# A change to a kernel

A Trainium2 kernel in Tile. Each change is traced through the code before it is run; then its result is given, and at the end why.

## The inputs

From the reference program:

~~~python
D_MODEL = 1024
BATCH = 1
SEQ = 512
DEPTH = 2
CHUNK = 64
N_MIXERS = 2
N_SB_LAYERS = (DEPTH + 1) // 2
N_TM_LAYERS = DEPTH // 2
SB_HEADS = 16
SB_HEAD_DIM = D_MODEL // SB_HEADS
SB_QBLOCK = 128
TM_CHUNK = 128
TM_GROUPS = 8
TM_GROUP_DIM = D_MODEL // TM_GROUPS
D_FF = -(-8 * D_MODEL // (3 * 256)) * 256
EPS = 1e-6
kernel_name = "hybrid_stickbreak_tokenmlp_swiglu"
_drawn_inputs = setup_inputs
def setup_inputs(seed: int = 0) -> dict:
    key = jax.random.key(seed)
    ks = jax.random.split(key, 24)
    D = D_MODEL
    def nrm(k, shape, s):
        return jax.random.normal(k, shape, jnp.float32) * s
    return {
        "x": nrm(ks[0], (BATCH, SEQ, D), 1.0),
        "c": nrm(ks[1], (BATCH, D), 1.0),
        "mix_ada_w": nrm(ks[2], (DEPTH, D, 3 * D), 0.5 * D ** -0.5),
        "mix_ada_b": nrm(ks[3], (DEPTH, 3 * D), 0.02),
        "mix_pre_g": 1.0 + nrm(ks[4], (DEPTH, D), 0.02),
        "mix_post_g": 1.0 + nrm(ks[5], (DEPTH, D), 0.02),
        "sb_w_qkv": nrm(ks[6], (N_SB_LAYERS, D, 3 * D), D ** -0.5),
        "sb_w_o": nrm(ks[7], (N_SB_LAYERS, D, D), D ** -0.5),
        "tm_w_in": nrm(ks[8], (N_TM_LAYERS, D, 2 * D), D ** -0.5),
        "tm_ln_g": 1.0 + nrm(ks[9], (N_TM_LAYERS, D), 0.02),
        "tm_w_s": nrm(ks[10], (N_TM_LAYERS, TM_GROUPS, TM_CHUNK, TM_CHUNK), TM_CHUNK ** -0.5),
        "tm_b_s": 1.0 + nrm(ks[11], (N_TM_LAYERS, TM_GROUPS, TM_CHUNK), 0.02),
        "tm_w_out": nrm(ks[12], (N_TM_LAYERS, D, D), D ** -0.5),
        "ffn_ada_w": nrm(ks[13], (DEPTH, D, 3 * D), 0.5 * D ** -0.5),
        "ffn_ada_b": nrm(ks[14], (DEPTH, 3 * D), 0.02),
        "ffn_pre_g": 1.0 + nrm(ks[15], (DEPTH, D), 0.02),
        "ffn_post_g": 1.0 + nrm(ks[16], (DEPTH, D), 0.02),
        "ffn_w_gate": nrm(ks[17], (DEPTH, D, D_FF), D ** -0.5),
        "ffn_w_up": nrm(ks[18], (DEPTH, D, D_FF), D ** -0.5),
        "ffn_w_down": nrm(ks[19], (DEPTH, D_FF, D), D_FF ** -0.5),
    }
def setup_inputs(seed=0):
    import zlib
    import numpy as np
    out = dict(_drawn_inputs(seed))
    spreads = {}
    factors = {'mix_pre_g': 5.84,
     'mix_post_g': 6.536,
     'tm_ln_g': 59.49,
     'tm_b_s': 52.241,
     'ffn_pre_g': 5.039,
     'ffn_post_g': 22.288}
    for name, (base, spread) in spreads.items():
        noise = np.random.default_rng([zlib.crc32(name.encode()), seed]).standard_normal(out[name].shape)
        drawn = base * np.exp(spread * noise) if base else spread * noise
        out[name] = __import__('jax').numpy.asarray(drawn.astype(out[name].dtype))
    for name, factor in factors.items():
        out[name] = (out[name] * factor).astype(out[name].dtype)
    return out
~~~

## The kernel

This version passes the check below. Parts that the changes do not touch are left out, as marked.

~~~python
from contextlib import ExitStack
import numpy as np
import concourse.bass as bass
import concourse.tile as tile
from concourse import mybir
from concourse._compat import with_exitstack
F32 = mybir.dt.float32
F32R = mybir.dt.float32r
AF = mybir.ActivationFunctionType
ALU = mybir.AluOpType
P = 128
T = 512
NT = T // P
D = 1024
KD = D // P
DFF = 2816
KF = DFF // P
# ... lines 18 to 20 left out
def trunk(ctx: ExitStack, tc: tile.TileContext, A: dict, out: bass.AP):
    nc = tc.nc
    consts = ctx.enter_context(tc.tile_pool(name="consts", bufs=1))
    wraw = ctx.enter_context(tc.tile_pool(name="wraw", bufs=2))
    wpool = ctx.enter_context(tc.tile_pool(name="wpool", bufs=5))
    adas = ctx.enter_context(tc.tile_pool(name="adas", bufs=1))
    npool = ctx.enter_context(tc.tile_pool(name="npool", bufs=2))
    small = ctx.enter_context(tc.tile_pool(name="small", bufs=4))
    s4 = ctx.enter_context(tc.tile_pool(name="s4", bufs=28))
    dram = ctx.enter_context(tc.tile_pool(name="dram", bufs=1, space=bass.MemoryType.DRAM))
    psum = ctx.enter_context(tc.tile_pool(name="psum", bufs=1, space=bass.MemoryType.PSUM))
    uid = [0]
    last_sqrt = [None]
    last_act = [None]
    def nm(s):
        uid[0] += 1
        return f"{s}_{uid[0]}"
    def slot(dt, name, a=2, b=512):
# ... lines 39 to 45 stand in the diff
            self.engine, self.prev, self.chain = engine, None, False
        def __getattr__(self, name):
            f = getattr(self.engine, name)
            def call(*a, **k):
                b = f(*a, **k)
                if self.chain and self.prev is not None:
                    order(b, self.prev)
# ... lines 53 to 59 stand in the diff
        pe["prev"] = b
    def order(b, before):
        tc.add_manual_dep(
            b.ins, before.ins.name,
# ... lines 64 to 66 left out
    def mm(o, l, r, start, stop, after=None):
        b = nc.tensor.matmul(o, l, r, start=start, stop=stop, skip_group_check=True)
        pe_op(b)
        if after is not None:
            order(b, after)
    last_tp = [None]
    def transpose(o, i):
        last_tp[0] = nc.tensor.transpose(o, i, ident)
        pe_op(last_tp[0])
    def mm3(o, lh, ll, rh, rl, start, stop):
# ... lines 77 to 84 stand in the diff
        else:
            act.activation(hi, src, AF.Copy)
        dve.tensor_tensor(lo, src, hi.bitcast(F32), ALU.subtract)
    stream = []
    got = []
# ... lines 90 to 92 left out
    raws = []
    def wload():
        src, a, b, key = stream[len(raws)]
        if src is None:
            raws.append(block_loads(key[1]))
            return
        raw = wraw.tile([P, a, b], F32, tag="raw", name=nm("raw"))
        load(raw[:], src)
        raws.append(raw)
    def wemit():
        n = len(got)
        src, a, b, key = stream[n]
# ... lines 105 to 111 left out
        raw = raws[n]
# ... lines 113 to 117 left out
    def wtile(a, b):
        turn[0] = (turn[0] + 1) % sum(c for _, c in wpools)
        pool = wpools[0][0] if turn[0] < wpools[0][1] else wpools[1][0]
        return (
            pool.tile([P, a, b], F32R, tag="wh", name=nm("wh")),
            pool.tile([P, a, b], F32R, tag="wl", name=nm("wl")),
        )
    def block_loads(idx):
        x = wraw.tile([P, KD, P], F32, tag="raw", name=nm("rawx"))
        y = fwork["raw"].tile([P, KD, P], F32, tag="raw2", name=nm("rawy"))
# ... lines 128 to 130 left out
    def blocks(xr, yr):
# ... lines 132 to 136 left out
        f13 = fp.tile([P, KD, P], F32, tag="f13", name=nm("f13"))
# ... lines 138 to 150 left out
        def half(t, i):
# ... lines 152 to 156 left out
    taken = [0]
    def wget(src, look=3):
        n = taken[0]
        taken[0] += 1
        while len(got) < min(n + 1 + look, len(stream)):
            wemit()
        assert stream[n][3] == src, (stream[n][3], src)
        return got[n]
    def wadd(key, a, b, *idx):
        ap = A[key]
# ... lines 167 to 176 stand in the diff
    for i in range(1, NPAIR):
        wadd("wqk", 8, P, i, 0)
        wadd("wqk", 8, P, i, 1)
    for k in range(KD):
        wadd("wo", 1, D, k)
    for l in range(2):
        for f in range(NH):
            wadd("wgu", 8, P, l, f, 0)
# ... lines 185 to 192 stand in the diff
            for hf in range(2):
                for j in range(4):
                    wadd("win_v", 2, 512, hf, j)
            for m in range(NU, KD):
                wadd("win_u", 8, P, m)
            for k in range(KD):
# ... lines 199 to 245 stand in the diff
            ]
            self.gen = self.run()
            self.todo = [(s, part, k) for _, _, s, part in self.parts for k in range(KD)]
            self.raws = []
# ... lines 250 to 263 stand in the diff
                        load(raw, A["ada"][s, part, k])
                        yield
                    else:
                        self.ahead(1 + (k + 1 < KD or name != self.parts[-1][0]))
                        raw = self.raws.pop(0)
                    ada_stt(acc, raw, k)
                    if not self.slots:
                        yield
            for name, at, s, part in self.parts:
                acc = ada[name, at]
# ... lines 274 to 277 left out
                for b in range(2):
                    c = slice(b * 512, (b + 1) * 512)
                    h = adas.tile([P, 512], F32R, tag="acch", name=nm("acch"))
                    l = adas.tile([P, 512], F32R, tag="accl", name=nm("accl"))
# ... lines 282 to 284 left out
                    ps = self.bank()
# ... lines 286 to 293 left out
        def step(self, n=1):
            while n and next(self.gen, self) is not self:
                n -= 1
            return n
    def rms(part, first=None):
        bias = epsb
        if first is not None:
            bias = small.tile([P, 1], F32, tag="ss", name=nm("ss"))
            dve.tensor_scalar(bias[:], first, 1.0 / D, EPS, ALU.mult, ALU.add)
        sd = small.tile([P, 1], F32, tag="sd", name=nm("sd"))
        last_sqrt[0] = act.activation(sd[:], part, AF.Sqrt, bias=bias[:], scale=1.0 / D)
        r = small.tile([P, 1], F32, tag="r", name=nm("r"))
        return sd, r
# ... lines 307 to 310 left out
    def hTk(hT, k, lo, n):
        h, l = hT[k // 2]
        return h[:, k % 2, lo : lo + n], l[:, k % 2, lo : lo + n]
# ... lines 314 to 318 left out
        halves = [slice(0, 512), slice(512, D)]
        sq = [small.tile([P, 1], F32, tag=f"sq{hf}", name=nm("sq")) for hf in range(2)]
        t = npool.tile([P, D], F32, tag="n", name=nm("t"))
        for hf, c in enumerate(halves):
# ... lines 323 to 325 left out
            dve.tensor_tensor(t[:, c], y[hf][:], ada["G", s][:, c], ALU.mult)
# ... lines 327 to 336 left out
        sx = small.tile([P, 1], F32, tag="sx", name=nm("sx"))
        act.activation(junk[:], x[:], AF.Square, accum_out=sx[:])
        sd, r1 = rms(sx[:])
        dve.tensor_tensor(t[:], x[:], ada["A", s], ALU.mult)
# ... lines 341 to 380 left out
    def x_load(tt):
        t = slot(F32, "x", 1, D)[:, 0, :]
        load(t, xd[tt][:] if tt in xd else A["x"][tt * P : (tt + 1) * P, :])
        return t
    def out_proj(s, nk, get_act, wkey, J, bg, hT, nxt=(), pre=None, S=None, steps=0, bg2=None):
        last = 0 if steps else 3
# ... lines 387 to 389 left out
        def step(k, tt, a, w, halves=(0, 1)):
            for hf in halves:
                if k == 0 or k == mid and tt == last:
                    y[tt][hf] = bank("y", "p" if tt == last else "b")
                mm3(
                    y[tt][hf][:],
                    a[0][:, tt * P : (tt + 1) * P], a[1][:, tt * P : (tt + 1) * P],
                    w[0][:, 0, hf * 512 : (hf + 1) * 512],
                    w[1][:, 0, hf * 512 : (hf + 1) * 512],
                    k == 0 or k == mid and tt == last, k == nk - 1 or k + 1 == mid and tt == last,
                )
# ... lines 401 to 420 left out
        tail = [
# ... lines 422 to 425 left out
        xs = {tt: x_load(tt) for tt in range(2)}
        xin = xs.get
        for tt in range(NT):
# ... lines 429 to 439 left out
        for n, tt in enumerate((2, 3)):
# ... lines 441 to 443 left out
        if nxt:
            evacs.append(nxt[2]())
            with tc.issue_after(last_sqrt[0].ins):
                for f in evacs:
                    f()
        if hT is not None:
            for f in late:
                f()
# ... lines 452 to 569 stand in the diff
    o8 = []
    with tc.tile_pool(name="att", bufs=1) as att, tc.tile_pool(name="att2", bufs=6) as att2:
        qk = {}
        own = [slice(0, 64), slice(64, P)]
        qlow = att.tile([P, 2, 2, T], F32R, name="qlow")
        for h in range(2):
            nc.gpsimd.memset(qlow[own[1 - h], :, h, :].bitcast(F32), 0.0)
        def evac_q(i, pq):
            q = slot(F32R, "q")
            for h in range(2):
                act.activation(q[own[h], h, :], pq[own[h], :], AF.Copy, scale=0.125)
            for h in range(2):
                dve.scalar_tensor_tensor(
                    qlow[own[h], i % 2, h, :], pq[own[h], :], 0.125,
# ... lines 584 to 590 stand in the diff
            for h in range(2):
                act.activation(kt[own[h], h, :], pk[own[h], :], AF.Copy)
            for h in range(2):
                dve.tensor_tensor(
                    kt[own[1 - h], h, :], pk[own[h], :], kt[own[h], h, :].bitcast(F32),
                    ALU.subtract,
                )
            qk[i].append(kt)
        early = {"y": {3: [None, None], 2: [None, None]}, "w": []}
        def filler():
            for i in range(1, NPAIR):
                for e, evac in enumerate((evac_q, evac_k)):
                    pb = bank("pqk", "p")
# ... lines 604 to 611 left out
            for tt, y in early["y"].items():
                tok = slice(tt * P, (tt + 1) * P)
                for k, w in enumerate(early["w"]):
                    for hf in range(2):
                        if k == 0:
                            y[hf] = bank("y", "p" if tt == 3 else "b")
                        c = slice(hf * 512, (hf + 1) * 512)
                        mm3(
                            y[hf][:], o8[k][:, 0, tok], o8[k][:, 1, tok],
                            w[0][:, 0, c], w[1][:, 0, c], k == 0, False,
                        )
                        yield
# ... lines 624 to 644 stand in the diff
            vhf = i // 4
            def layout(js):
                offs, N = {}, 0
                for j in js:
                    offs[j] = N
                    N += T - P * j
                return offs, N
            def scores(js):
                q, kt = qk[i]
                offs, N = layout(js)
                for h in range(2):
                    for j in js:
                        o, n = offs[j], T - P * j
                        js_ = slice(j * P, (j + 1) * P)
                        mm(
                            zb[h][:, o : o + n], q[:, h, js_], kt[:, h, j * P : T],
                            j == js[0], False,
                        )
                        mm(
                            zb[h][:, o : o + n], qlow[:, i % 2, h, js_], kt[:, h, j * P : T],
                            False, True,
# ... lines 666 to 688 stand in the diff
                n = 0
                for jj, js in blocks:
                    for j in js:
                        g, o = weights[j]
                        o += (jj - j) * P
# ... lines 694 to 700 stand in the diff
                    n = 0
                    for jj, js in blocks:
                        w = len(js) * P
                        for h in range(2):
                            mm(
                                av[own[h], js[0] * P : js[0] * P + w],
                                V[vhf][jj // 2][:, jj % 2, vc][:, own[h]],
                                turned[blocks, h][:, n : n + w],
                                blocks is LATE and n == 0, blocks is EARLY[1] and jj == 3,
                            )
                        n += w
            def finish():
                o = slot(F32R, "o")
# ... lines 714 to 727 stand in the diff
        cur = attend(0)
        for k in range(KD):
            if k % 2 == 0:
                wv = wget(("wv", 1, k // 2))
# ... lines 732 to 747 stand in the diff
            if more:
                cur = attend(i + 1)
            F = iter(zip(FILLS[i], SUMS[i]))
            def rest():
                n, sums = next(F)
                fill(n)
                bg.step(sums)
            for group, js in zip((LATE, *EARLY), (B31, B2, B0)):
# ... lines 756 to 758 left out
                if more:
                    cur[0](js)
                rest()
# ... lines 762 to 771 stand in the diff
        t = slot(F32R, "as")
        split(t[:, 0, :], t[:, 1, :], src)
        return t[:, 0, :], t[:, 1, :]
    jpool = ctx.enter_context(tc.tile_pool(name="jpool", bufs=1))
    junk = jpool.tile([P, D], F32, name="junk")
    fpool = ctx.enter_context(tc.tile_pool(name="fpool", bufs=2))
    fwork["pool"] = fpool
    class Ffn:
        def __init__(self, s, li, hT, S):
            self.s, self.li, self.hT, self.S = s, li, hT, S
            self.act = []
            self.ws = {}
# ... lines 784 to 787 left out
        def unit(self, f, lo, n, look=3):
# ... lines 789 to 806 left out
        def seven(self, f):
            W = wget(("blocks", (self.li, f - NH)), 1)
            R1, R2, R3 = [bank(n)[:, :256] for n in ("r1", "r2", "r3")]
            S = {n: (lambda k, t=self.S[n]: (t[0][:, k, :], t[1][:, k, :])) for n in "1234"}
# ... lines 811 to 820 left out
            lo, hi = slice(0, 256), slice(256, T)
            s1, u1, s5 = [e[:, i, :] for i in range(3)]
# ... lines 823 to 844 left out
        def run(self, bg0, bg, bg2, steps, nhT, nxt, nS=None):
            for f in range(NH):
                self.unit(f, 256, 256)()
            for f in range(NH, KF):
                self.seven(f)()
# ... lines 850 to 859 stand in the diff
        for k in range(KD):
            for c in range(0, n, 256):
                h, l = hB(hT, k, lo + c, 256)
                mm3(
# ... lines 864 to 881 left out
    def gmlp(bg, hT, nhT, nS, nxt):
        wsr = wraw.tile([P, KD, P], F32, tag="raw", name="wsr")
# ... lines 884 to 901 left out
        vb = [bank("v") for _ in range(NT)]
        for k in range(KD):
            if k % 2 == 0:
                wv = wget(("win_v", 0, k // 2))
# ... lines 906 to 908 left out
        for tt in range(NT):
            v_gelu(vb, tt, 0)
        vb = [bank("v") for _ in range(NT)]
# ... lines 912 to 918 left out
        tail = [wget(("win_v", 1, j)) for j in (2, 3)]
        st = small.tile([P, NT, 2, 6], F32, tag="bns", bufs=1, name=nm("bns"))
        mv = small.tile([P, NT, 2], F32, tag="mv", bufs=1, name=nm("mv"))
        for tt in range(NT):
# ... lines 923 to 928 left out
        sd = small.tile([P, NT], F32, tag="sd4", bufs=1, name=nm("sd4"))
# ... lines 930 to 932 left out
        for tt in range(NT):
# ... lines 934 to 959 left out
        def part(k):
# ... lines 961 to 994 left out
def _layout(i):
# ... lines 996 to 999 left out
    def blocks(a, b):
        return (
            np.concatenate([a[:, :, :4], b[:, :, 4:]], 2),
            np.concatenate([a[:, :, 4:], b[:, :, :4]], 2),
        )
    def slabs(w):
        return w.reshape(-1, P, 1, w.shape[1])
    def vhalf(w):
# ... lines 1008 to 1014 stand in the diff
    a["wo"] = slabs(i["sb_w_o"][0])
    gu = [(fout(i["ffn_w_gate"][l]), fout(i["ffn_w_up"][l])) for l in range(2)]
    a["wgu"] = np.stack([np.stack([g[:3], u[:3]], 1) for g, u in gu])
    a["wx"], a["wy"] = [np.stack(t) for t in zip(*[blocks(g[3:], u[3:]) for g, u in gu])]
    a["wdown"] = np.stack([slabs(i["ffn_w_down"][l]) for l in range(2)])
    a["win_u"] = fout(i["tm_w_in"][0][:, :D])
    a["win_v"] = vhalf(i["tm_w_in"][0][:, D:])
    a["wout"] = slabs(i["tm_w_out"][0])
    a["ws"] = i["tm_w_s"][0][:, ::-1, ::-1].transpose(2, 0, 1)
    a["bs"] = i["tm_b_s"][0][:, ::-1].reshape(1, D)
    ada, adab = [], []
    for l in range(2):
        for n in ("mix", "ffn"):
            w, b = i[n + "_ada_w"][l], i[n + "_ada_b"][l]
            ada.append(w.reshape(KD, P, 3, D).transpose(2, 0, 1, 3))
# ... lines 1030 to 1062 stand in the diff
    from concourse.bass_utils import run_bass_kernel_spmd
    i = {k: np.asarray(v) for k, v in inputs.items()}
    nc = bacc.Bacc("TRN2", target_bir_lowering=False, num_devices=1, dynamic_dma_scratch_size=1024)
    arrays, aps = {}, {}
    for k, v in _layout(i).items():
        arrays["in_" + k] = v
        aps[k] = nc.dram_tensor("in_" + k, v.shape, mybir.dt.from_np(v.dtype), kind="ExternalInput").ap()
# ... lines 1070 to 1074 left out
~~~

## The check

Each version is built for the chip and then run in the instruction-level simulator with its race detector on. The run must end, and the outputs must be finite and agree with the reference within bounds. A version can fail by a data race, a semaphore race, a deadlock, NaN or inf, wrong values, a read of memory that it has not written, or a refusal by the build. The simulator fills memory that was never written with NaN and refuses most reads of bytes that still belong to an earlier tile. Tile gives a tile its slot at its first write; tiles of one tag take their slots in the order in which the code first writes them, while other ready work may be reordered; a deadlock over slots is found when the kernel is built.

## Change 1, to the kernel above

~~~diff
--- before.py
+++ after.py
@@ -39,7 +39,6 @@
         return s4.tile([P, a, b], dt, tag="s4", name=nm(name))
     def bank(name, tag="b"):
         return psum.tile([P, 512], F32, tag=tag, bufs=6 if tag == "b" else 2, name=nm(name))
-    act = nc.scalar
     pe = {"prev": None, "chain": False}
     class Written:
         def __init__(self, engine):
@@ -53,7 +52,7 @@
                 self.prev = b
                 return b
             return call
-    dve = Written(nc.vector)
+    dve, act = Written(nc.vector), Written(nc.scalar)
     def pe_op(b):
         if pe["chain"] and pe["prev"] is not None:
             order(b, pe["prev"])
@@ -77,8 +76,8 @@
         mm(o, lh, rh, start, False)
         mm(o, lh, rl, False, False)
         mm(o, ll, rh, False, stop)
-    def load(dst, src):
-        nc.sync.dma_start(out=dst, in_=src)
+    def load(dst, src, queue=nc.sync):
+        queue.dma_start(out=dst, in_=src)
     def split(hi, lo, src, hi_dve=False):
         if hi_dve:
             dve.tensor_copy(hi, src)
@@ -167,10 +166,18 @@
         stream.append((ap[idx], a, b, (key,) + idx))
     NH = 3
     NU = 5
+    LAST = (
+        [("o", 0), ("o", 1), ("s", 2), ("o", 3), ("s", 4), ("o", 5), ("s", 6), ("o", 7), ("s", 8),
+         ("o", 9), ("o", 10)],
+        [("m", 2), ("o", 0), ("x", 2), ("s", 4), ("o", 1), ("s", 6), ("o", 3), ("s", 8), ("o", 5),
+         ("o", 7), ("o", 9), ("o", 10)],
+    )
+    NLAST = 3
     wadd("wv", 2, 512, 0, 0)
     wadd("wqk", 8, P, 0, 0)
+    wadd("wv", 2, 512, 0, 1)
     wadd("wqk", 8, P, 0, 1)
-    for j in range(1, 4):
+    for j in range(2, 4):
         wadd("wv", 2, 512, 0, j)
     for j in range(4):
         wadd("wv", 2, 512, 1, j)
@@ -185,8 +192,17 @@
             wadd("wgu", 8, P, l, f, 1)
         for f in range(NH, KF):
             stream.append((None, 0, 0, ("blocks", (l, f - NH))))
-        for f in range(KF):
-            wadd("wdown", 1, D, l, f)
+        if l == 0:
+            for f in range(KF):
+                wadd("wdown", 1, D, l, f)
+        else:
+            for half, items in enumerate(LAST):
+                for kind, j in items:
+                    if kind != "x":
+                        stream.append((
+                            A["wdown"][l, 2 * j : 2 * j + 2, :, 0, half * 512 : (half + 1) * 512]
+                            .rearrange("f p c -> p f c"), 2, 512, ("half", half, j),
+                        ))
         if l == 0:
             for m in range(NU):
                 wadd("win_u", 8, P, m)
@@ -199,47 +215,48 @@
                 wadd("wout", 1, D, k)
     st0 = tc.tile_pool(name="st0", bufs=1)
     stp = st0.__enter__()
-    def ada0_raw(b, q):
-        nk, n = (4, 256) if b < 2 else (2, 512)
-        raw = stp.tile([P, nk, n], F32, tag="ra", bufs=8, name=nm("ada0"))
-        load(raw[:], A["ada0s"][b, q] if b < 2 else A["ada0p"][b - 2, q])
+    def ada0_raw(k):
+        raw = stp.tile([P, 2, D + 2], F32, tag="ra", bufs=4, name=nm("ada0"))
+        if k:
+            load(raw[:], A["ada0w"][k])
+        else:
+            for i in range(2):
+                load(raw[:, i, :], A["ada0w"][k, :, i])
         return raw
-    cT = consts.tile([P, KD], F32, name="cT")
-    load(cT[:], A["c"])
-    x0, a0 = [], []
-    for tt in range(NT):
-        xt = slot(F32, "x0", 1, 1024)
-        load(xt[:, 0, :], A["x"][tt * P : (tt + 1) * P, :])
-        x0.append(xt[:, 0, :])
-        if tt == 0:
-            identt = consts.tile([P, P], F32, name="identt")
-            load(identt[:], A["consts"][:, 0, :])
-            cols = consts.tile([P, 4, KD], F32, name="cols")
-            load(cols[:], A["cols"])
-        elif tt == 3:
-            a0.extend(ada0_raw(0, q) for q in range(2))
+    pack = consts.tile([P, KD + P + 2 * KD], F32, name="pack")
+    load(pack[:], A["pack"])
+    cT, ident = pack[:, :KD], pack[:, KD : KD + P]
+    cols = pack[:, KD + P :].rearrange("p (a b) -> p a b", a=2)
+    x0 = [slot(F32, "x0", 1, 1024)[:, 0, :] for _ in range(NT)]
+    for tt, xt in enumerate(x0):
+        load(xt, A["x"][tt * P : (tt + 1) * P, :])
+    ra = {0: ada0_raw(0)}
     wload()
-    a1 = [ada0_raw(1, q) for q in range(2)]
+    ra[1] = ada0_raw(1)
     wload()
-    ident = identt[:]
+    ra[2] = ada0_raw(2)
+    raws.append(stp.tile([P, 2, 512], F32, name="rawv"))
+    load(raws[2][:], stream[2][0])
+    ra[3] = ada0_raw(3)
     ones_r = consts.tile([P, P], F32R, name="ones")[:]
+    scr = stp.tile([P, D + 2], F32, name="scr")
+    nc.gpsimd.memset(scr[:, D:], 1.0)
+    pe["chain"] = dve.chain = act.chain = True
     epsb = consts.tile([P, 1], F32, name="epsb")
     dve.memset(epsb[:], EPS)
-    oneb = consts.tile([P, 1], F32, name="oneb")
-    dve.memset(oneb[:], 1.0)
     sc = consts.tile([P, KD], F32, name="sc")
-    last_act[0] = act.activation(sc[:], cT[:], AF.Silu)
-    with tc.issue_after(last_act[0].ins):
-        nc.scalar.preload_act_table_set("sqrt_and_others")
-    lng = cols[:, 3, :]
+    act.activation(sc[:], cT, AF.Silu)
+    act.preload_act_table_set("sqrt_and_others")
+    lng = cols[:, 1, :]
     def ada_stt(acc, w, kk):
         dve.scalar_tensor_tensor(
             acc, w, sc[:, kk : kk + 1], acc, ALU.mult, ALU.add
         )
     ada = {}
     class Bg:
-        def __init__(self, *parts, slots=False):
+        def __init__(self, *parts, slots=False, queue=nc.sync):
             self.slots = slots
+            self.queue = queue
             self.bank = lambda: bank("adaps", "p")
             self.parts = [
                 (n, int(s), int(s) + (n != "G"), {"G": 2, "A": 1, "B": 0}[n]) for n, s in parts
@@ -250,14 +267,14 @@
         def ahead(self, n):
             while len(self.raws) < n:
                 raw = fwork["raw"].tile([P, D], F32, tag="raw2", name=nm("rawada"))[:]
-                load(raw, A["ada"][self.todo.pop(0)])
+                load(raw, A["ada"][self.todo.pop(0)], self.queue)
                 self.raws.append(raw)
         def run(self):
             for name, at, s, part in self.parts:
                 acc = slot(F32, name, 1, D)[:, 0, :]
                 ada[name, at] = acc
                 nc.gpsimd.memset(acc, 0.0)
-                load(acc[0:1, :], A["adab"][s, part])
+                load(acc[0:1, :], A["adab"][s, part], self.queue)
                 for k in range(KD):
                     if self.slots:
                         raw = slot(F32, "rawada", 1, D)[:, 0, :]
@@ -452,118 +469,163 @@
     def sqrt_table():
         with tc.issue_after(last_act[0].ins):
             nc.scalar.preload_act_table_set("sqrt_and_others")
-    bg = Bg("G0", "A0", "B0")
-    b1 = consts.tile([P, KD], F32, name="b1")
-    dve.tensor_scalar(b1[:], cols[:, 0, :], 1.0, None, ALU.add)
+    bg = Bg("G0", "A0", "B0", queue=nc.gpsimd)
     xhT = [slot(F32, "xhT") for _ in range(4)]
-    def norm0(tt):
-        xt = x0[tt]
+    def square0(tt, engine):
         junk = npool.tile([P, D], F32, tag="n", name=nm("junk"))
         sx = small.tile([P, 1], F32, tag="sx", name=nm("sx"))
-        act.activation(junk[:], xt, AF.Square, accum_out=sx[:])
-        sd, r1 = rms(sx[:])
+        if engine is act:
+            act.activation(junk[:], x0[tt], AF.Square, accum_out=sx[:])
+        else:
+            dve.scalar_tensor_tensor(
+                junk[:], x0[tt], 1.0, x0[tt], ALU.mult, ALU.mult, accum_out=sx[:]
+            )
+        return sx
+    def norm0(tt, sd, r1):
         dve.reciprocal(r1[:], sd[:])
-        dve.tensor_scalar(xt, xt, r1[:, 0:1], None, ALU.mult)
-    def turn0(tt):
-        xt = x0[tt]
-        for q in range(2):
-            ps = bank("tp0")
-            for k in range(4):
-                kk = q * 4 + k
-                transpose(ps[:, k * P : (k + 1) * P], xt[:, kk * P : (kk + 1) * P])
-            for k2 in range(2):
-                dst = xhT[q * 2 + k2][:, :, tt * P : (tt + 1) * P]
-                src = ps[:, k2 * 256 : (k2 + 1) * 256].rearrange("p (a b) -> p a b", a=2)
-                if q and tt < 2:
-                    dve.tensor_copy(dst, src)
-                else:
-                    act.activation(dst, src, AF.Copy)
+        dve.tensor_scalar(x0[tt], x0[tt], r1[:, 0:1], None, ALU.mult)
+    tps = {}
+    def turn0(tt, q):
+        ps = bank("tp0", "p" if q and tt > 1 else "b")
+        for k in range(4):
+            kk = q * 4 + k
+            transpose(ps[:, k * P : (k + 1) * P], x0[tt][:, kk * P : (kk + 1) * P])
+        tps[tt, q] = ps
+    def turned0(tt, q, engine):
+        ps = tps[tt, q]
+        for k2 in range(2):
+            dst = xhT[q * 2 + k2][:, :, tt * P : (tt + 1) * P]
+            src = ps[:, k2 * 256 : (k2 + 1) * 256].rearrange("p (a b) -> p a b", a=2)
+            if engine is dve:
+                dve.tensor_copy(dst, src)
+            else:
+                act.activation(dst, src, AF.Copy)
     hT = new_hT()
     V = [[slot(F32, "V") for _ in range(2)] for _ in range(2)]
     def v_step(vb, hf, k, w):
         for part in range(2):
             v_part(vb, k, w, part)
-    def v_part(vb, k, w, part):
-        for tt in range(NT):
-            h = hTk(hT, k, tt * P, P)[part]
-            for e in range(2 - part):
-                mm(
-                    vb[tt][:], h, w[e][:, k % 2, :], k == 0 and part + e == 0,
-                    k == KD - 1 and part == 1,
-                )
+    def v_part(vb, k, w, part, es=None):
+        for es in [es] if es else [range(2 - part)]:
+            for tt in range(NT):
+                h = hTk(hT, k, tt * P, P)[part]
+                for e in es:
+                    mm(
+                        vb[tt][:], h, w[e][:, k % 2, :], k == 0 and part + e == 0,
+                        k == KD - 1 and part == 1,
+                    )
     def v_evac(vb, hf):
         for tt in range(NT):
             act.activation(V[hf][tt // 2][:, tt % 2, :], vb[tt][:], AF.Copy)
-    onec = oneb[:, 0:1]
-    def ada0_sum(raws, n, nk, tag="acch"):
-        acc = adas.tile([P, 512], F32, tag=tag, name=nm("acc"))
-        nc.gpsimd.memset(acc[:, :n], 0.0)
-        for q, raw in enumerate(raws):
-            for k in range(nk):
-                ada_stt(acc[:, :n], raw[:, k, :], q * nk + k)
-        return acc
-    def cols0(acc, n):
-        ps = bank("ab0", "p")
-        for i in range(n):
-            mm(ps[:, i : i + 1], acc[:, i * P : (i + 1) * P], onec, True, True)
-        return ps
-    def h0(ps, i, k):
-        Ac = small.tile([P, 1], F32, tag="Ac", name=nm("Ac"))
-        Bc = small.tile([P, 1], F32, tag="Bc", name=nm("Bc"))
-        dve.tensor_scalar(
-            Ac[:], ps[:, i : i + 1], b1[:, k : k + 1], cols[:, 2, k : k + 1], ALU.add, ALU.mult
+    def ada_row(k, i):
+        if i == 0:
+            ab[k] = small.tile([P, 2], F32, tag="ab", name=nm("ab"))
+        w = ra[k][:, i, :]
+        dve.scalar_tensor_tensor(
+            w, w, 1.0, scr[:], ALU.mult, ALU.mult, accum_out=ab[k][:, i : i + 1]
         )
-        dve.tensor_scalar(Bc[:], ps[:, i + 1 : i + 2], cols[:, 1, k : k + 1], None, ALU.add)
+        if i == 1:
+            dve.tensor_scalar(ab[k][:, 0:1], ab[k][:, 0:1], cols[:, 0, k : k + 1], None, ALU.mult)
+    ab = {}
+    def high0(k):
         xk = xhT[k // 2][:, k % 2, :]
+        for o in (hTk(hT, k, 0, T)[0], xk):
+            last_act[0] = act.activation(
+                o, xk, AF.Identity, scale=ab[k][:, 0:1], bias=ab[k][:, 1:2]
+            )
+    def low0(k):
         h, l = hTk(hT, k, 0, T)
-        act.activation(h, xk, AF.Identity, scale=Ac[:], bias=Bc[:])
-        act.activation(xk, xk, AF.Identity, scale=Ac[:], bias=Bc[:])
-        dve.tensor_tensor(l, xk, h.bitcast(F32), ALU.subtract)
+        dve.tensor_tensor(l, xhT[k // 2][:, k % 2, :], h.bitcast(F32), ALU.subtract)
+    def qk0(e, *ks):
+        for k in ks:
+            h, l = hTk(hT, k, 0, T)
+            w = wqk0[e]
+            mm3((pq0, pk0)[e][:], w[0][:, k, :], w[1][:, k, :], h, l, k == 0, k == KD - 1)
     wv0, wqk0 = [], []
-    def qk0_step(k):
-        for w, pb in zip(wqk0, (pq0, pk0)):
-            h, l = hTk(hT, k, 0, T)
-            mm3(pb[:], w[0][:, k, :], w[1][:, k, :], h, l, k == 0, k == KD - 1)
+    scp = [bank("sc0") for _ in range(2)]
+    for k in range(KD):
+        mm(
+            scp[k // 4][:, k % 4 * P : (k % 4 + 1) * P],
+            sc[:, k : k + 1].to_broadcast([P, P]), ident, True, True,
+        )
+    r0 = {}
+    r0[0] = rms(square0(0, dve)[:])
+    norm0(0, *r0[0])
+    turn0(0, 0)
+    r0[1] = rms(square0(1, act)[:])
+    act.activation(scr[:, 0:512], scp[0][:], AF.Copy)
+    r0[2] = rms(square0(2, act)[:])
+    r0[3] = rms(square0(3, act)[:])
+    norm0(1, *r0[1])
+    turn0(1, 0)
+    dve.tensor_copy(scr[:, 512:D], scp[1][:])
+    for tt in range(2):
+        turn0(tt, 1)
+    norm0(2, *r0[2])
+    turn0(2, 0)
+    turn0(2, 1)
+    ada_row(0, 0)
+    norm0(3, *r0[3])
+    turn0(3, 0)
+    turn0(3, 1)
+    ada_row(0, 1)
     for tt in range(NT):
-        norm0(tt)
-        turn0(tt)
-    acc = ada0_sum(a0, 256, 4)
-    wv0.append(wget(("wv", 0, 0), 0))
-    a2 = [ada0_raw(2, q) for q in range(4)]
-    h0(cols0(acc, 2), 0, 0)
-    acc = ada0_sum(a1, 256, 4, "accl")
+        turned0(tt, 0, act)
+    w, raw = wtile(2, 512), raws[0]
+    wv0.append(w)
+    got.append(w)
+    taken[0] += 1
+    act.activation(w[0][:, 0, :], raw[:, 0, :], AF.Copy)
+    high0(0)
+    for tt in range(2):
+        turned0(tt, 1, act)
+    dve.tensor_tensor(w[1][:, 0, :], raw[:, 0, :], w[0][:, 0, :].bitcast(F32), ALU.subtract)
+    vb = [bank("v0") for _ in range(2)]
+    pq0, pk0 = bank("pq"), bank("pk")
+    vb += [bank("v0") for _ in range(2)]
+    for es in range(2):
+        v_part(vb, 0, w, 0, (es,))
+    ada_row(1, 0)
+    act.activation(w[0][:, 1, :], raw[:, 1, :], AF.Copy)
+    low0(0)
+    v_part(vb, 0, w, 1)
+    ada_row(1, 1)
+    dve.tensor_tensor(w[1][:, 1, :], raw[:, 1, :], w[0][:, 1, :].bitcast(F32), ALU.subtract)
     wqk0.append(wget(("wqk", 0, 0), 0))
-    vb = [bank("v0") for _ in range(NT)]
-    pq0, pk0 = bank("pq"), bank("pk")
-    v_part(vb, 0, wv0[0], 0)
-    h0(cols0(acc, 2), 0, 1)
-    v_part(vb, 0, wv0[0], 1)
-    wqk0.append(wget(("wqk", 0, 1), 0))
-    wload()
-    acc = ada0_sum(a2, 512, 2)
-    for b in range(1, 4):
-        if b > 1:
-            v_step(vb, 0, 2 * b - 2, wv0[b - 1])
-        qk0_step(2 * b - 2)
-        an = [ada0_raw(b + 2, q) for q in range(4)] if b < 3 else []
-        if b == 1:
-            v_step(vb, 0, 1, wv0[0])
-        ps = cols0(acc, 4)
-        h0(ps, 0, 2 * b)
-        wv0.append(wget(("wv", 0, b), 0))
-        h0(ps, 2, 2 * b + 1)
-        if b < 3:
-            wload()
-            acc = ada0_sum(an, 512, 2, ("acch", "accl")[b % 2])
-        if b > 1:
-            v_step(vb, 0, 2 * b - 1, wv0[b - 1])
-        qk0_step(2 * b - 1)
-    for k in (6, 7):
-        v_step(vb, 0, k, wv0[3])
-        qk0_step(k)
+    high0(1)
+    for k in range(1, KD):
+        if k < KD - 1:
+            ada_row(k + 1, 0)
+        low0(k)
+        if k == 3:
+            wqk0.append(wget(("wqk", 0, 1), 0))
+        if k < KD - 1:
+            ada_row(k + 1, 1)
+        if k in (3, 5):
+            wv0.append(wget(("wv", 0, k // 2 + 1), 0))
+        for j in {2: (4,), 3: (5, 6), 4: (7,)}.get(k, ()):
+            ra[j] = ada0_raw(j)
+        v_step(vb, 0, k, wv0[k // 2])
+        for j in range(k - (k == 1), k + 1):
+            qk0(0, j)
+        if k == 3:
+            qk0(1, 0, 1, 2, 3)
+        elif k > 3:
+            qk0(1, k)
+        if k == 1:
+            wv0.append(wget(("wv", 0, 1), 0))
+        if k < KD - 1:
+            high0(k + 1)
+        if k == 1:
+            for tt in range(2, NT):
+                turned0(tt, 1, act)
+        if k == 3:
+            table = act.preload_act_table_set("sigmoid_and_others")
+    pe["chain"] = dve.chain = act.chain = False
     cc = stp.tile([P, P], F32, name="cc")
-    load(cc[:], A["consts"][:, 2, :])
-    act.activation(ones_r, cc[:], AF.Copy)
+    load(cc[:], A["consts"][:, 1, :])
+    with tc.issue_after(last_act[0].ins):
+        act.activation(ones_r, cc[:], AF.Copy)
     st0.__exit__(None, None, None)
     fwork["raw"] = ctx.enter_context(tc.tile_pool(name="wraw2", bufs=2))
     v_evac(vb, 0)
@@ -584,7 +646,7 @@
                     q[own[h], h, :].bitcast(F32), ALU.mult, ALU.subtract,
                 )
             for h in range(2):
-                act.activation(q[own[1 - h], h, :], pq[own[h], :], AF.Copy, scale=0.125)
+                act.activation(q[own[1 - h], h, :], q[own[h], h, :].bitcast(F32), AF.Copy)
             qk[i] = [q]
         def evac_k(i, pk):
             kt = slot(F32R, "k")
@@ -624,21 +686,30 @@
         NEARLY = 4
         FIRST = (4, 4, 6)
         FILLS = ((2, 3, 2, 3, 2, 3, 1),) * 5 + (
-            (2, 2, 2, 2, 2, 2, 0), (1, 2, 1, 2, 1, 1, 0), (3, 0, 2, 0, 2, 1, 0),
+            (2, 2, 2, 2, 2, 2, 0), (4, 2, 1, 1, 0, 0, 0), (3, 0, 2, 0, 2, 1, 0),
         )
-        SUMS = ((0, 1, 0, 1, 0, 0, 0),) * 6 + ((1, 1, 1, 1, 1, 1, 0), (1, 0, 1, 0, 1, 1, 0))
+        SUMS = ((1, 0, 1, 0, 1, 0, 0),) * 6 + ((1, 1, 1, 1, 1, 1, 0), (1, 0, 1, 0, 1, 1, 0))
         fgen = filler()
-        def fill(n, at=None):
-            for j in range(n):
+        def fill(n):
+            for _ in range(n):
                 next(fgen, None)
-                if j == at:
-                    bg.step(1)
-        tri = att.tile([P, T + 4], F32, name="tri")
+        tri = att.tile([P, T + P], F32, name="tri")
         nc.gpsimd.memset(tri[:], 0.0)
-        nc.gpsimd.memset(tri[:, :1], 1.0)
-        load(tri[:, 1 : P + 1], A["consts"][:, 1, :])
-        left = att.tile([P, 2, T + 4], F32, name="left")
-        nc.gpsimd.memset(left[:], 1.0)
+        for j in range(2):
+            load(tri[:, j * P : (j + 1) * P], A["consts"][:, 0, :])
+        minus = att.tile([P, 1], F32, name="minus")
+        nc.gpsimd.memset(minus[:], -1.0)
+        def v_next(hf):
+            after = [npool.tile([P, 2, 512], F32, tag="n", name=nm("after")) for _ in range(2)]
+            nc.gpsimd.memset(after[1][96:P, 1, :], 0.0)
+            move = nc.gpsimd.dma_start
+            for n in range(2):
+                move(out=after[n][0 : P - 1, :, :], in_=V[hf][n][1:P, :, :])
+                move(out=after[n][P - 1 : P, 0, :], in_=V[hf][n][0:1, 1, :])
+            move(out=after[0][P - 1 : P, 1, :], in_=V[hf][1][0:1, 0, :])
+            def step_v(n):
+                dve.tensor_tensor(V[hf][n][:], after[n][:], V[hf][n][:], ALU.subtract)
+            return step_v
         def attend(i):
             weights = {}
             vc = slice(i % 4 * P, (i % 4 + 1) * P)
@@ -666,23 +737,19 @@
                         )
                 wide = js[0] != 2
                 g = att.tile(
-                    [P, 2, T + 4 if wide else 260], F32, tag=f"ga{wide}",
+                    [P, 2, N], F32, tag=f"ga{wide}",
                     bufs=3 if wide else 1, name=nm("ga"),
                 )
                 with tc.issue_after(table.ins):
                     for h in range(2):
                         last_act[0] = act.activation(g[:, h, :N], zb[h][:, :N], AF.Sigmoid, scale=-1.0)
+                m = 0 if len(js) == 2 else P
                 for h in range(2):
-                    for e, j in enumerate(js):
-                        o, n = offs[j], T - P * j
-                        dve.tensor_tensor_scan(
-                            left[:, h, o + 1 : o + e + 1 + n], g[:, h, o - e : o + n],
-                            tri[:, 1 - e : n + 1], 1.0, ALU.mult, ALU.max,
-                        )
-                M = N + len(js) - 1
-                dve.tensor_tensor(g[:, :, :M], left[:, :, :M], left[:, :, 1 : M + 1], ALU.subtract)
-                for e, j in enumerate(js):
-                    weights[j] = (g, offs[j] + e)
+                    dve.tensor_tensor_scan(
+                        g[:, h, :], g[:, h, :], tri[:, m : m + N], 1.0, ALU.mult, ALU.max,
+                    )
+                for j in js:
+                    weights[j] = (g, offs[j])
             turned = {}
             def flip(blocks, h):
                 ps = tw[h]
@@ -694,7 +761,7 @@
                         transpose(ps[:, n : n + P], g[:, h, o : o + P])
                         n += P
                 ar = att2.tile([P, T], F32, tag="ar", name=nm("ar"))
-                act.activation(ar[:, :n], ps[:, :n], AF.Copy)
+                act.activation(ar[:, :n], ps[:, :n], AF.Identity, bias=minus[:])
                 turned[blocks, h] = ar
             def values():
                 for blocks in (LATE, *EARLY):
@@ -714,14 +781,13 @@
                 o8.append(o)
                 split(o[:, 0, :], o[:, 1, :], av[:])
             return scores, flip, values, finish
-        with tc.issue_after(last_sqrt[0].ins):
-            table = nc.scalar.preload_act_table_set("sigmoid_and_others")
-        pe["chain"] = dve.chain = True
+        pe["chain"] = True
         evac_q(0, pq0)
         evac_k(0, pk0)
         B31, B2, B0 = (3, 1), (2,), (0,)
         LATE = ((2, (2,)), (3, (2, 3)))
         EARLY = ((0, (0,)), (1, (0, 1))), ((2, (0, 1)), (3, (0, 1)))
+        step_v = v_next(0)
         vb = [bank("v1") for _ in range(NT)]
         zb = [bank("z") for _ in range(2)]
         bg.bank = None
@@ -732,16 +798,20 @@
             v_step(vb, 1, k, wv)
             if k in (1, 4):
                 cur[0](B31 if k == 1 else B2)
-            bg.step(1)
+            if k >= 6:
+                step_v(k - 6)
+            if k < 6:
+                bg.step(1)
         v_evac(vb, 1)
         tw = [bank("tw") for _ in range(2)]
         av = bank("av")
         spare = bank("spare")
         bg.bank = lambda: spare
-        fill(6, 1)
+        dve.chain = act.chain = True
+        fill(6)
         cur[0](B0)
         for n in FIRST:
-            fill(n, 1)
+            fill(n)
         for i in range(NPAIR):
             scores, flip, values, finish = cur
             more = i + 1 < NPAIR
@@ -762,10 +832,14 @@
             values()
             finish()
             rest()
+            if i == 0:
+                step_v = v_next(1)
+            if i in (1, 2):
+                step_v(i - 1)
         for _ in fgen:
             bg.step(1)
         bg.step(99)
-        pe["chain"] = dve.chain = False
+        pe["chain"] = dve.chain = act.chain = False
     wpool2 = ctx.enter_context(tc.tile_pool(name="wpool2", bufs=1))
     wpools.append((wpool2, 1))
     def act_split(src):
@@ -850,10 +924,149 @@
                 if f % 3:
                     bg0.step(1)
             bg0.step(99)
+            if self.li == 1:
+                return self.last()
             out_proj(
                 self.s, KF, lambda k: act_split(self.act[k // 2][:, k % 2, :]),
                 lambda k: ("wdown", self.li, k), 4, bg, nhT, nxt, None, nS, steps, bg2,
             )
+        def last(self):
+            W, T, AS, SS = {}, {}, {}, {}
+            def prepare(half, kind, j):
+                if kind == "x":
+                    return
+                a = self.act[j]
+                raw = None
+                W[half, j] = w = wget(("half", half, j), 0)
+                AS[half, j] = slot(F32R, "as"), slot(F32R, "as")
+                split(AS[half, j][0][:], AS[half, j][1][:], a[:])
+                if kind == "o":
+                    return
+                raw = raws[taken[0] - 1][:].rearrange("p f (c n) -> p (f c) n", c=2)
+                t = fpool.tile([P, 4, 256], F32, tag="f13", name=nm("tf"))
+                dve.tensor_tensor(
+                    t[:, 0:2, :], raw[:, 0:4:3, :], raw[:, 1:2, :].to_broadcast([P, 2, 256]), ALU.add
+                )
+                dve.tensor_tensor(t[:, 2, :], t[:, 0, :], raw[:, 3, :], ALU.add)
+                dve.tensor_tensor(t[:, 3, :], t[:, 2, :], raw[:, 2, :], ALU.add)
+                T[half, j] = wtile(4, 256)
+                split(T[half, j][0][:], T[half, j][1][:], t[:])
+                if j in SS:
+                    return
+                lo, hi = slice(0, 256), slice(256, 512)
+                f = npool.tile([P, 4, 256], F32, tag="n", name=nm("sf"))
+                dve.tensor_tensor(f[:, 0, :], a[:, 0, lo], a[:, 0, hi], ALU.subtract)
+                dve.scalar_tensor_tensor(
+                    f[:, 1, :], f[:, 0, :], -1.0, a[:, 1, hi], ALU.mult, ALU.subtract
+                )
+                dve.tensor_tensor(
+                    f[:, 2:4, :], f[:, 1:2, :].to_broadcast([P, 2, 256]), a[:, :, lo], ALU.add
+                )
+                SS[j] = slot(F32R, "S", 4, 256), slot(F32R, "S", 4, 256)
+                split(SS[j][0][:], SS[j][1][:], f[:])
+            halves = [slice(0, 512), slice(512, D)]
+            begun = set()
+            def one(X, tt, c, a, w):
+                o = X[:, c]
+                mm(o, a[0], w[0], id(X) not in begun, False)
+                begun.add(id(X))
+                mm(o, a[0], w[1], False, False)
+                mm(o, a[1], w[0], False, False)
+            def plain(X, half, j, tts):
+                for tt in tts:
+                    for f in range(2):
+                        c = slice(tt * P, (tt + 1) * P)
+                        one(
+                            X[tt], tt, slice(0, 512), [t[:, f, c] for t in AS[half, j]],
+                            [t[:, f, :] for t in W[half, j]],
+                        )
+            def seven(X, M, half, j, kinds):
+                def a(f, h):
+                    return lambda sub: [
+                        t[:, f, h * 256 + sub * P : h * 256 + (sub + 1) * P] for t in AS[half, j]
+                    ]
+                def s(n):
+                    return lambda sub: [t[:, n, sub * P : (sub + 1) * P] for t in SS[j]]
+                def b(f, c):
+                    return [t[:, f, c * 256 : (c + 1) * 256] for t in W[half, j]]
+                def u(n):
+                    return [t[:, n, :] for t in T[half, j]]
+                lo, hi = slice(0, 256), slice(256, 512)
+                if "m" in kinds:
+                    for m, at, w in (
+                        (0, a(0, 0), b(0, 0)), (1, s(1), u(2)), (2, s(2), u(0)), (3, s(0), u(1)),
+                    ):
+                        for sub in range(2):
+                            one(M[m], sub, (lo, hi)[sub], at(sub), w)
+                if "x" in kinds:
+                    for tt, c, at, w in (
+                        (0, lo, a(1, 0), b(1, 0)), (0, hi, s(3), b(1, 1)), (2, lo, a(1, 1), u(3)),
+                    ):
+                        for sub in range(2):
+                            one(X[tt + sub], sub, c, at(sub), w)
+            def joined(M):
+                K = [slot(F32, "K") for _ in range(2)]
+                m = [t[:].rearrange("p (s n) -> p s n", s=2) for t in M]
+                lo, hi = slice(0, 256), slice(256, 512)
+                e = fpool.tile([P, 3, 256], F32, tag="e", name=nm("s5"))[:, 0:2, :]
+                u1 = fpool.tile([P, 3, 256], F32, tag="e", name=nm("u1"))[:, 0:2, :]
+                act.activation(K[0][:, :, lo], m[0], AF.Copy)
+                act.activation(e, m[2], AF.Copy)
+                dve.tensor_tensor(u1, m[1], K[0][:, :, lo], ALU.add)
+                dve.tensor_tensor(K[1][:, :, lo], m[3], u1, ALU.add)
+                dve.tensor_tensor(K[0][:, :, hi], e, u1, ALU.subtract)
+                dve.tensor_tensor(K[1][:, :, hi], e, K[1][:, :, lo], ALU.subtract)
+                return [K[tt // 2][:, tt % 2, :] for tt in range(NT)]
+            items = [(half, *i) for half in range(2) for i in LAST[half]]
+            ready = 0
+            Y, sq = [], [[], []]
+            def ahead(n):
+                nonlocal ready
+                while ready < min(n + 3, len(items)):
+                    prepare(*items[ready])
+                    ready += 1
+            n = 0
+            for half in range(2):
+                X = [bank("X") for _ in range(NT)]
+                M = [bank("M", "b" if i < 2 else "p") for i in range(4)]
+                left = sum(k in "sx" for k, _ in LAST[half])
+                tail = items[-NLAST:] if half else []
+                while n < len(items) and items[n][0] == half and items[n] not in tail:
+                    ahead(n)
+                    _, kind, j = items[n]
+                    n += 1
+                    if kind == "o":
+                        plain(X, half, j, range(NT))
+                    else:
+                        seven(X, M, half, j, "mx" if kind == "s" else kind)
+                        left -= kind != "m"
+                        if left == 0:
+                            K = joined(M)
+                            left = -1
+                if half:
+                    break
+                for tt in range(NT):
+                    dve.tensor_tensor(K[tt], X[tt][:], K[tt], ALU.add)
+                    sq[0].append(small.tile([P, 1], F32, tag="sq0", name=nm("sq")))
+                    act.activation(junk[:, halves[0]], K[tt], AF.Square, accum_out=sq[0][tt][:])
+                    dve.tensor_tensor(K[tt], K[tt], ada["G", 3][:, halves[0]], ALU.mult)
+                Y = K
+            ahead(len(items))
+            sqrt_table()
+            xs = [x_load(tt) for tt in range(NT)]
+            for tt in range(NT):
+                for i in tail:
+                    plain(X, 1, i[2], (tt,))
+                x, c = xs[tt], halves[1]
+                dve.tensor_tensor(K[tt], X[tt][:], K[tt], ALU.add)
+                sq1 = small.tile([P, 1], F32, tag="sq1", name=nm("sq"))
+                act.activation(junk[:, c], K[tt], AF.Square, accum_out=sq1[:])
+                sd, r2 = rms(sq1[:], sq[0][tt][:])
+                dve.tensor_tensor(K[tt], K[tt], ada["G", 3][:, c], ALU.mult)
+                dve.reciprocal(r2[:], sd[:])
+                for c, y in zip(halves, (Y[tt], K[tt])):
+                    dve.scalar_tensor_tensor(x[:, c], y, r2[:, 0:1], x[:, c], ALU.mult, ALU.add)
+                    load(out[tt * P : (tt + 1) * P, c], x[:, c])
     u4 = []
     def u_unit(hT, m, lo, n, w):
         ub = bank("u")
@@ -1008,7 +1221,6 @@
         return w.reshape(4, 2, P, 2, 512).transpose(3, 0, 2, 1, 4)
     a = {}
     a["x"] = i["x"][0][::-1]
-    a["c"] = i["c"][0].reshape(KD, P).T
     wqkv = i["sb_w_qkv"][0]
     a["wqk"] = np.stack([fout(wqkv[:, :D]), fout(wqkv[:, D : 2 * D])], 1)
     a["wv"] = vhalf(wqkv[:, 2 * D :])
@@ -1030,33 +1242,25 @@
             adab.append(b.reshape(3, 1, D))
     a["ada"], a["adab"] = np.stack(ada), np.stack(adab)
     w = i["mix_ada_w"][0].reshape(KD, P, 3, KD, P)
-    t = np.stack([w[:, :, 1], w[:, :, 0]], 3)
-    s = t[:, :, :2].reshape(2, 4, P, 2, 256)
-    a["ada0s"] = s.transpose(3, 0, 2, 1, 4)
-    s = t[:, :, 2:].reshape(4, 2, P, 3, 512)
-    a["ada0p"] = s.transpose(3, 0, 2, 1, 4)
+    b0 = i["mix_ada_b"][0]
+    t = np.zeros((KD, P, 2, D + 2), np.float32)
+    for n in range(2):
+        part = w[:, :, 1 - n].reshape(D, KD, P)
+        t[:, :, n, :D] = part.transpose(1, 2, 0)
+        t[:, :, n, D] = b0[(1 - n) * D : (2 - n) * D].reshape(KD, P)
+    t[:, :, 0, D + 1] = 1.0
+    a["ada0w"] = t
     a["pre_g"] = np.stack([i["mix_pre_g"][0], i["ffn_pre_g"][0], i["mix_pre_g"][1], i["ffn_pre_g"][1]])
     a["post_g"] = np.stack(
         [i["mix_post_g"][0], i["ffn_post_g"][0], i["mix_post_g"][1], i["ffn_post_g"][1]]
     )
-    b0 = i["mix_ada_b"][0]
-    a["cols"] = np.stack(
-        [
-            b0[D : 2 * D].reshape(KD, P).T, b0[:D].reshape(KD, P).T,
-            i["mix_pre_g"][0].reshape(KD, P).T, i["tm_ln_g"][0].reshape(KD, P).T,
-        ],
-        1,
-    )
     r = np.arange(P)
     one = np.ones((P, P), np.float32)
-    a["consts"] = np.stack(
-        [
-            np.eye(P, dtype=np.float32),
-            np.where(r[:, None] >= r[None, :], one, 0 * one),
-            one,
-        ],
-        1,
-    )
+    cols = [
+        i["mix_pre_g"][0].reshape(KD, P).T, i["tm_ln_g"][0].reshape(KD, P).T,
+    ]
+    a["pack"] = np.concatenate([i["c"][0].reshape(KD, P).T, np.eye(P, dtype=np.float32), *cols], 1)
+    a["consts"] = np.stack([np.where(r[:, None] >= r[None, :], one, 0 * one), one], 1)
     return {k: f(v) for k, v in a.items()}
 def kernel(**inputs):
     import concourse.bacc as bacc
~~~

### Trace

1. Hunks in order.
- `act` becomes a `Written` wrapper, so ScalarE can be chained; `load` takes a queue.
- Stream: `wv(0,1)` moves ahead of `wqk(0,1)`; layer 1's `wdown` becomes 22 `("half", half, j)` entries of [128, 2, 512].
- Prologue: tag `ra` [128, 2, 1026], bufs 4; `pack` holds `cT`, `ident`, `cols`; new `rawv`, `scr`; three chains on.
- `Bg` loads take a queue; the first uses `nc.gpsimd`.
- Norm, transposes and ada rewritten: banks `sc0`, `tp0`, `v0`, `pq`, `pk` over tags b (6) and p (2).
- `evac_q` third copy reads `q` instead of `pq`.
- `FILLS`, `SUMS`, `tri` [128, 640], `minus`, `v_next` (tag n, Pool DMAs).
- In-place scan on `g`; `ar` gets bias −1; table preload moves; `step_v` calls.
- `Ffn.last`: X, M banks, tags `f13`, `e`, `n`, `s4`, `wh`/`wl`.
- `_layout`: `ada0w`, `pack`, two-plane `consts`.

2. Stream indices. `wload` fills `raws[0]`, `raws[1]`; `rawv` is `raws[2]`, loaded from `stream[2]` = `wv(0,1)`. Entry 0 is taken by hand (`got.append(w)`, `taken[0] += 1`). Then `wget` asks `wqk(0,0)`, `wv(0,1)` at k=1, `wqk(0,1)` and `wv(0,2)` at k=3, `wv(0,3)` at k=5: indices 1 to 5, as the stream lists them. `wv0[k // 2]` needs index 1 at k=2, 2 at k=4, 3 at k=6; each is appended earlier.

3. Ada values. `scp` column blocks are `sc[:,k]` broadcast times `ident`, so `scr[p, k*128+n] = sc[n,k]`. `scr[:, D:]` is memset to 1.0; both halves below D are copied before `ada_row(0, 0)`. Row 0 sums W·sc + bias + 1, then takes `cols[:, 0]` (pre_g); row 1 sums shift + bias + 0. `lng = cols[:, 1, :]` matches the new `cols` list. `ra[4]` is loaded in trip k=2 and first read at k=3 by `ada_row(4, 0)`; 5 and 6 at k=3, read at 4 and 5; 7 at k=4, read at 6. `ra[6]` reuses a slot whose readers (`ada_row(2, ·)`, trip 1) are earlier in the DVE chain.

4. Prologue PSUM. Tag b in order: `scp0`, `scp1`, tp(0,0), tp(1,0), tp(0,1), tp(1,1) fill six. tp(2,0) needs `scp0` freed: the `act` copy precedes it. tp(3,0) needs `scp1`: the DVE copy precedes it. tp(2,1), tp(3,1) take both p banks. `vb[0..3]` follow the four `turned0(tt, 0, act)`, and `pq0`, `pk0` the two `turned0(tt, 1, act)`; those ScalarE copies wait for data only from earlier transposes, and by the chain for the ScalarE work ahead of them. Is `xhT[2]`, `xhT[3]` complete before `high0(4)`? Tokens 256 to 511 are copied at k=1, `high0(4)` is issued at k=3. Yes. `qk0(0, ·)` covers 0,1 at k=1, then 2..7; `qk0(1, ·)` covers 0..3 at k=3, then 4..7, with `start` at k=0 only.

5. Small tags. Four `rms` calls give four `sd`, `r`, `sx` tiles against `bufs=4`. `junk` (tag n, two slots) is freed by its single writer.

6. Attention algebra. Old weights were `L[n-1] − L[n]` with `L[-1] = 1`. Tri column n is 1 where row ≥ n, holding L at 1 under the mask. New: `ar = L − 1`, V replaced by `V[n+1] − V[n]`, last token 0 − V. Summation by parts gives Σ(L[n]−1)(V[n+1]−V[n]) with the top boundary −(L[511]−1)V[511]... expanded, the coefficient of V[n] is (L[n−1]−1) − (L[n]−1), the old weight; masked positions contribute 0. For B31, N = 128 + 384 = 512, m=0: columns 0..127 tri, 128..255 tri, 256..511 zero. At column 128 tri is 1 for every row, which resets the scan between blocks 3 and 1. For B2, m=128, N=256; for B0, m=128, N=512, ending at 640 = T+P.

7. `v_next` coverage. Rows 0..126 of both tiles come from rows 1..127. `after[n][127, 0]` takes `V[n][0, 1]`; `after[0][127, 1]` takes `V[1][0, 0]`; `after[1][127, 1]` keeps the memset, whose rows 96..126 the later move overwrites under Tile's write-after-write edge. All moves are traced before `step_v` rewrites V. `step_v` of half 1 runs at i=1,2, before pair 4 reads `V[1]`. The `after` tiles hold both n slots meanwhile; whether the `Bg` tail uses tag n sits in lines left out.

8. `evac_q`: the copy from `q[own[h]]` to `q[own[1-h]]` crosses partitions as before, single input, already scaled by 0.125. The bytes are written by the first loop. Both SBUF inputs in `step_v` and `ada_row` start at partition 0.

9. `last`, coverage. KF=22 gives j=0..10. Half 0: o 0,1,3,5,7,9,10 and s 2,4,6,8. Half 1: m/x 2, s 4,6,8, o 0,1,3,5,7,9,10. Both complete; `left` is 4 in each. Product check with A11=a(0,0), A21=a(0,1), A12=a(1,0), A22=a(1,1); raw rows B11, B12, B21, B22. t0=B11+B12, t1=B22+B12, t2=B11+B12+B22, t3=all four. s0=A11−A21, s1=A21−A11−A22, s2=s1+A11, s3=s1+A12. u1=m0+m1=A21B11−A22B11+s1(B12+B22). K1lo=u1+m3=A21B11−A22(B11+B12+B22); adding A22·t3 gives A21B11+A22B21. K0hi=m2−u1=A11B12−s1B22+… : m2=(A21−A22)(B11+B12), difference = (A21−A22−s1)B12 − s1B22 = A11B12 − s1B22; adding s3·B22 gives A11B12+A12B22. K1hi=m2−K1lo=A21B12+A22B22. All four blocks are right.

10. Written-bits. The Trainium skill (PSUM — Partial Sum Buffer) states that a first matmul clears the bits of the whole bank on the quadrants it writes and later ones overwrite where clear. `begun` gives one `start` per bank. X is first written by `plain` j=0 over all 512 columns in both halves; M's `hi` half overwrites cleared bits. Can `id(X)` repeat across halves? The new list is built while the old tiles are still bound, so X differs from old X and old M; new M could take an id of a freed old X object. If so a `start` is lost and sums land on stale bits. Whether tiles are freed depends on references Tile keeps for dependency tracking, so this stays a possibility only. Order among matmuls on a shared bank rests on Tile's dependency edges, since `pe["chain"]` is off here.

11. Slots in `last`. Half 1 opens with `m`: M0, M1 take the b slots freed by `joined`; X waits for half 0's evacuation, which needs only half 0's matmuls. `W` and `T` share `wh`/`wl`, 5+1 slots; three items ahead such as s2, o3, s4 need 5, and older tiles free as TensorE advances. In the tail, o7, o9, o10 hold three. Tag `s4` at the tail: `act` 3, `AS` 6, K 4, xs 4, G 1, well under 28; at the start 11 `act` plus `AS`, `SS`, K approach about 26, tight but freeing. `sq0` has four live against four slots; another shape under `f13` is sized to the maximum.

12. Space. `st0` holds `ra` 4×8208, `rawv` 4096, `scr` 4104, `cc` 512 = 41544 bytes against 32768+512 before; `att` loses `left`. The total cannot be formed from the printed lines. More Pool DMAs are added under the 1024 scratch size; the 127-row moves carry 127 runs each, and the Trainium skill does not say how that setting bounds them.

13. Weighing. No traced path shows a certain fault. Possible ones, in order met: build refusal on `st0` space or Pool DMA scratch, a slot deadlock under the three chains, a repeated `id`, precision of the differenced V. The riskiest new access is `step_v` reading `after[1][127, 1]`, closed by `nc.gpsimd.memset(after[1][96:P, 1, :], 0.0)`. The version is expected to pass.

Verdict before the run: it passes the check (chance of passing: 62 in 100).

### Result

The version read memory that it had not written, or went out of bounds.

~~~text
RuntimeError: Attempt to read data for psum tensor M_1742_10981 (id: 272) accessed memory that's potentially conflicting with
  - M_1637_10415 (line 41, id: 264)
~~~

## Trying a fix

Step 10 found it: `begun` stores `id(X)` without holding the tile, so a second-half M, here M_1742, can inherit a freed X's id. Its `start` is lost, and its matmul adds onto bytes of M_1637. A repair must keep every recorded tile alive.

~~~diff
--- before.py
+++ after.py
@@ -966,9 +966,9 @@
                 split(SS[j][0][:], SS[j][1][:], f[:])
             halves = [slice(0, 512), slice(512, D)]
-            begun = set()
+            begun = {}
             def one(X, tt, c, a, w):
                 o = X[:, c]
                 mm(o, a[0], w[0], id(X) not in begun, False)
-                begun.add(id(X))
+                begun[id(X)] = X
                 mm(o, a[0], w[1], False, False)
                 mm(o, a[1], w[0], False, False)
~~~

With the tile held as the dictionary's value, no later tile can take its id, so each of the sixteen banks gets exactly one `start`. No instruction, slot or byte is added; `raws` and `W` already hold old tiles in the same way, so the references should not delay a release. The build, and the run up to the second half, got through. What remains is a fault in the tail or in the compared values. Chance of passing: 88 in 100.

The patched version passed the check.

The run confirms that holding the recorded tiles ends the refused read and that the values agree; the patched version was not run on a chip. The patch cures the fault: each tile again gets its `start`. It gives up no overlap and no part of the change. "each of the sixteen banks" is false: each half creates four X and four M tiles, so sixteen tiles share PSUM's eight banks. "A repair must keep every recorded tile alive" is too strict: a `start` flag taken from the position in the loops, or `begun` emptied once a half's X and M lists are built, would also give each tile its `start`.

## Why change 1 failed

The deciding rule is Python's: an id is unique only while its object lives. The refusal of the resulting read is the simulator's. Before the change, the printed `start` flags came from loop positions such as `k == 0`, which do not depend on the life of an object.

A chip would be harmed too (not run): the Trainium skill (PSUM — Partial Sum Buffer) states that a matmul without the first flag adds where earlier matmuls left the bit set. Half 0 wrote all 512 columns of its banks, so the new sums would land on half 0's products with no error.

The trace in hindsight. Step 10 named the mechanism, "new M could take an id of a freed old X object", then left it as "a possibility only": "Whether tiles are freed depends on references Tile keeps". It let a reference that is not printed decide. In the printed code `begun` holds integers, `mm` receives the slice `X[:, c]`, and after the rebinding no printed name holds the four old X objects, just as four like objects are built. Step 13 listed this third, in order met, called the read in `step_v` the riskiest new access instead, and forecast a pass.

Step 11's placing of new M0, M1 in freed M slots holds: a tile gets its slot at its first write, half 1's first item is `("m", 2)`, and the message shows an M on an earlier M's bytes. Step 11's "about 26" was never counted. Step 13's other suspects, space, Pool scratch, deadlock and the precision of the differenced V, stand unchanged in the patched version and were no faults under the check.

To carry over. Where a matmul's `start` flag is derived from `id()` of a tile across a loop that rebinds the tile lists, check that every recorded tile stays alive as long as its id is in the record, either because a printed line holds the tile or because the id is removed before another tile can be tested against it. If neither holds, a later tile can lose its `start` and accumulate on the bank's earlier contents.
